# Two-layer diffusion trunk: attention, convolution, pooling and gating branches, then MLP

A Trainium2 kernel in Tile, and a series of changes to it. Each change is traced through the code, then its result is given.

For each of two layers the kernel normalises x, runs attention, convolution, pooling and spatial-gating branches on it, merges them through gates, and adds an MLP. Weight slabs arrive by `sp.dma_start` in the fixed `ORDER`, are split into high and low float32r parts, and feed three-term matmuls that accumulate in PSUM. `_weave` interleaves `attention` with `fill`, and inside `attention` the two `context` generators are advanced by `next` calls placed between score, transpose and value units. PE and SP issue in code order through `manual_schedule`, while act, vec and pool work is ordered by priority and by tracked accesses to tiles. Slots of each tag are recycled once the last access to a tile is done.

## The inputs

The reference program's inputs, by name, type and shape:

~~~text
x_prompt: float32 [1, 128, 1024]
x_sample: float32 [1, 512, 1024]
cache_k: float32 [1, 2, 128, 2, 64]
cache_v: float32 [1, 2, 128, 2, 64]
c: float32 [1, 1024]
c_ctx: float32 [1024]
w_mod: float32 [2, 1024, 6144]
b_mod: float32 [2, 6144]
norm1_g: float32 [2, 1024]
w_in: float32 [2, 1024, 3328]
q_norm_g: float32 [2, 64]
k_norm_g: float32 [2, 64]
conv_w: float32 [2, 31, 512]
conv_b: float32 [2, 512]
conv_ln_g: float32 [2, 512]
conv_ln_b: float32 [2, 512]
pool_w: float32 [2, 4, 128, 128]
pool_scale: float32 [2, 512]
sgu_norm_g: float32 [2, 512]
sgu_w: float32 [2, 4, 128, 128]
sgu_b: float32 [2, 4, 128]
w_branch: float32 [2, 4, 512, 1024]
w_gate: float32 [2, 1024, 4096]
b_gate: float32 [2, 4096]
w_out: float32 [2, 1024, 1024]
norm2_g: float32 [2, 1024]
w_mlp_in: float32 [2, 1024, 4096]
w_mlp_out: float32 [2, 4096, 1024]
final_norm_g: float32 [1024]
~~~

## The kernel

This version passes the check below.

~~~python
from contextlib import ExitStack, contextmanager
import numpy as np
import concourse.bass as bass
import concourse.tile as tile
from concourse import mybir
from concourse._compat import with_exitstack
F32 = mybir.dt.float32
F32R = mybir.dt.float32r
AF = mybir.ActivationFunctionType
ALU = mybir.AluOpType
AX = mybir.AxisListType
P = 128
D = 1024
KC = D // P
DEPTH = 2
SEQ = 128
LAT = 512
T = SEQ + LAT
TH = T // 2
PAST = 128
NH, NKV, HD = 8, 2, 64
HE = HD // 2
CONV_W, CONV_K = 512, 31
PADC = CONV_K // 2
CB = PADC + SEQ + PADC + LAT + PADC
CO = SEQ + PADC + LAT
NG = 4
WINDOWS = (2, 4, 8, 16)
PP = 8
PB = PP + SEQ + PP + LAT + PP
DFF = 4096
EPS = 1e-6
GRID_W = 64
CONV_LATER = 6000
DMA_AHEAD = 4
FILL = 0.7
TCARGS = dict(schedule_with_timeline_sim=True)
SEGS = ((0, SEQ, 1), (SEQ, T, 0))
HALVES = ((0, TH), (TH, T))
P0 = 512 - TH
BR_ORDER = (0, 3, 2, 1)
def _order():
    r = [("q", i) for i in range(4)] + [("k", 0), ("v", 0)] + [("a", i) for i in range(8)]
    gate = lambda b: [("g", b, m) for m in range(8)]
    branch = lambda b: [("b", b, m) for m in range(4)]
    r += gate(0) + [("sv", i) for i in range(4)] + branch(0) + [("u", i) for i in range(4)]
    r += gate(3) + [("p", i) for i in range(4)] + branch(3)
    r += gate(2) + branch(2) + gate(1) + branch(1)
    r += [("o", m) for m in range(8)] + [("i", 0, j) for j in range(8)]
    for b in range(4):
        if b < 3:
            r += [("i", b + 1, j) for j in range(8)]
        r += [("f", b, m) for m in range(8)]
    return r
ORDER = _order()
NS = len(ORDER)
C_BMOD, C_N1, C_N2, C_BG = 0, 48, 56, 64
C_CW, C_CB, C_LG, C_LB, C_PS = 96, 220, 224, 228, 232
C_QE, C_QO, C_KG, C_KS, C_FG = 236, 237, 238, 239, 240
NC = 248
def _f(x):
    return x.bitcast(F32)
def _run(g):
    try:
        while True:
            next(g)
    except StopIteration as e:
        return e.value
def _weave(main, other, ratio):
    live, due = [main, other], 0.0
    while live:
        due += ratio
        while main in live and (due >= 1 or other not in live):
            due -= 1
            if next(main, StopIteration) is StopIteration:
                live.remove(main)
        if other in live and next(other, StopIteration) is StopIteration:
            live.remove(other)
@with_exitstack
def trunk(ctx, tc, a, o):
    nc = tc.nc
    vec, act, pool, pe, sp = nc.vector, nc.scalar, nc.gpsimd, nc.tensor, nc.sync
    uid = [0]
    def nm(s):
        uid[0] += 1
        return f"{s}{uid[0]}"
    def opened(name):
        return tc.tile_pool(name=name, bufs=1, reuse_waits="tile")
    cst = ctx.enter_context(tc.tile_pool(name="cst", bufs=1))
    wp = ctx.enter_context(tc.tile_pool(name="wp", bufs=1))
    hp = ctx.enter_context(tc.tile_pool(name="hp", bufs=1))
    sm = ctx.enter_context(tc.tile_pool(name="sm", bufs=1))
    ctx.enter_context(tc.manual_schedule(engines={mybir.EngineType.PE, mybir.EngineType.SP}))
    def maker(p, tag, bufs, width):
        def mk(n=width, dt=F32, base=tag):
            return p.tile([P, n], dt, tag=tag, bufs=bufs, padded_shape=[P, width], name=nm(base))
        return mk
    hslot = maker(hp, "h", 16, T)
    gx = maker(hp, "gx", 8, T)
    tmp = maker(hp, "tmp", 6, CB)
    acc = []
    @contextmanager
    def banks(**bufs):
        with tc.tile_pool(name=nm("acc"), bufs=1, space=bass.MemoryType.PSUM, reuse_waits="tile") as p:
            acc.append((p, bufs))
            yield
            acc.pop()
    def psum(tag):
        p, bufs = acc[-1]
        return p.tile([P, 512 if tag in ("pt", "po") else 1024], F32, tag=tag, bufs=bufs[tag], name=nm(tag))
    def small(n, dt=F32):
        bufs = 16 if n == 1 else 6
        return sm.tile([P, n], dt, tag=f"sm{n}", bufs=bufs, name=nm("sm"))
    def const(n, name, dt=F32):
        return cst.tile([P, n], dt, tag=name, name=name)
    @contextmanager
    def later(n):
        save = tc.cur_priority
        tc.cur_priority = save + n
        yield
        tc.cur_priority = save
    ident, ones_d, ones_c, ones_q, ones_k = (const(P, n) for n in ("ident", "ones_d", "ones_c", "ones_q", "ones_k"))
    pfix = const(NG * 32, "pfix")
    epsc = const(4, "epsc")
    cvec = const(2 * KC, "cvec")
    silu = const(KC * 32, "silu")
    modc = [const(96, f"mod{l}") for l in range(DEPTH)]
    lcol = [const(NC, f"cols{l}") for l in range(DEPTH)]
    bgh = const(32, "bgh")
    cw = const(4 * CONV_K, "cw")
    sp.dma_start(out=cvec, in_=a["cvec"])
    x = [gx(base="x") for _ in range(KC)]
    for c in range(KC):
        pool.dma_start(out=x[c], in_=a["x"][c])
    for l in range(DEPTH):
        pool.dma_start(out=lcol[l], in_=a["cols"][l])
    for t, n in ((ident, "ident"), (ones_q, "ones_q"), (ones_k, "ones_k"), (pfix, "pfix")):
        pool.dma_start(out=t, in_=a[n])
    for n, e in enumerate((EPS, HD * EPS)):
        vec.memset(epsc[:, n:n + 1], e)
    eps1, eps_q = (epsc[:, n:n + 1] for n in range(2))
    vec.memset(ones_d, 1.0 / D)
    vec.memset(ones_c, 1.0 / CONV_W)
    vec.memset(silu, 0.0)
    sv3 = silu.rearrange("p (k m) -> p k m", m=32)
    th, t2 = small(2 * KC), small(2 * KC)
    act.activation(th, cvec, AF.Tanh, scale=0.5)
    vec.scalar_tensor_tensor(t2, th, 1.0, cvec, ALU.add, ALU.mult)
    vec.tensor_scalar(sv3[:, :, 0:2], t2.rearrange("p (k s) -> p k s", s=2), 0.5, None, ALU.mult)
    qd = [tc.dram_tile([NH, 4, HE, T], F32, name=f"qd{l}") for l in range(DEPTH)]
    kd = [tc.dram_tile([2, P, T], F32, name=f"kd{l}") for l in range(DEPTH)]
    xd = tc.dram_tile([KC, P, T], F32, name="xd")
    order = [(l, s) for l in range(DEPTH) for s in range(NS)]
    nxt = {"dma": 0, "split": 0, "use": 0}
    raws, ready = {}, {}
    split_on = [vec]
    def raw_tile():
        return wp.tile([P, 1024], F32, tag="raw", bufs=3, name=nm("raw"))
    def split(src, mk, n, eng=None, mkl=None):
        h, lo = mk(n, F32R, "h"), (mkl or mk)(n, F32R, "l")
        act.activation(h, src, AF.Copy)
        (eng or vec).tensor_tensor(lo, src, _f(h), ALU.subtract)
        return h, lo
    wh_, wl_ = maker(wp, "wh", 3, 1024), maker(wp, "wl", 3, 1024)
    def advance(i):
        last = len(order) - 1
        while nxt["dma"] <= min(i + DMA_AHEAD, last):
            l, s = order[nxt["dma"]]
            r = raw_tile()
            sp.dma_start(out=r, in_=a["slabs"][l, s])
            raws[nxt["dma"]] = r
            nxt["dma"] += 1
        while nxt["split"] <= min(i + 2, last):
            n = nxt["split"]
            ready[n] = split(raws.pop(n), wh_, 1024, split_on[0], wl_)
            nxt["split"] += 1
    def use(*key):
        i = nxt["use"]
        assert ORDER[order[i][1]] == key, (key, ORDER[order[i][1]])
        nxt["use"] += 1
        advance(i)
        return tuple(w.rearrange("p (k c) -> p k c", c=P) for w in ready.pop(i))
    def step(v, w, kk, xk, first, last):
        (wh, wl), (xh, xl) = w, xk
        for pi, (w_, x_) in enumerate(((wh, xh), (wh, xl), (wl, xh))):
            for c0, c1 in HALVES:
                pe.matmul(v[:, c0:c1], w_[:, kk, :], x_[:, c0:c1], start=first and pi == 0, stop=last and pi == 2)
    def mtile(w, acts, k0=0):
        v = psum("ps")[:, P0:P0 + T]
        for k, xk in enumerate(acts):
            step(v, w, k0 + k, xk, k == 0, k == len(acts) - 1)
            yield
        return v
    def mtiles(keys, acts):
        vs = [psum(t)[:, P0:P0 + T] for t in ("ps", "ps", "sc")]
        ws = [use(*key) for key in keys]
        for k, xk in enumerate(acts):
            for v, w in zip(vs, ws):
                step(v, w, k, xk, k == 0, k == len(acts) - 1)
            yield
        return vs
    def mm3(dst, w, xk, first, last):
        (wh, wl), (xh, xl) = w, xk
        pe.matmul(dst, wh, xh, start=first, stop=False)
        pe.matmul(dst, wh, xl, start=False, stop=False)
        pe.matmul(dst, wl, xh, start=False, stop=last)
    def rstd_from(v, n, eps_t, eps, mk):
        r, u = mk(n, F32, "r"), mk(n, F32, "u")
        act.activation(r, v, AF.Abs_reciprocal_sqrt, bias=eps_t)
        vec.scalar_tensor_tensor(u, r, -0.5, r, ALU.mult, ALU.mult)
        vec.scalar_tensor_tensor(u, v, eps, u, ALU.add, ALU.mult)
        vec.scalar_tensor_tensor(r, u, 1.5, r, ALU.add, ALU.mult)
        return r
    def colsum(ones, src, n=T):
        hn = (n + 1) // 2
        v = psum("sc")[:, 512 - hn:512 - hn + n]
        for c0, c1 in ((0, hn), (hn, n)):
            pe.matmul(v[:, c0:c1], ones, src[:, c0:c1], start=True, stop=True)
        return v
    def sumsq(acc, xk, n, mk):
        q = mk(n, F32, "sq")
        act.activation(q, xk, AF.Square)
        if acc is None:
            return q
        vec.tensor_tensor(acc, acc, q, ALU.add)
        return acc
    def mod3(l, v):
        return modc[l].rearrange("p (v c s) -> p v c s", v=6, s=2)[:, v]
    def mod_steps(l, g):
        loads = [(k, j) for k in range(KC) for j in range(2)]
        got = {}
        def fetch(n):
            if n < len(loads):
                k, j = loads[n]
                got[n] = raw_tile()
                sp.dma_start(out=got[n], in_=a["w_mod"][l, k * P:(k + 1) * P, (2 * g + j) * D:(2 * g + j + 1) * D])
        fetch(0)
        yield
        t = psum("pt")
        for n, (k, j) in enumerate(loads):
            fetch(n + 1)
            r = got.pop(n)
            for hh in range(2):
                q = 2 * j + hh
                pe.matmul(t[32 * q:32 * q + 32], sv3[:, k, :], r[:, hh * 512:(hh + 1) * 512], start=k == 0, stop=k == KC - 1)
            yield
        rows = tmp(512)
        act.activation(rows, t, AF.Copy)
        yield
        tr = psum("pt")
        for nb in range(4):
            pe.transpose(tr[:, nb * P:(nb + 1) * P], rows[:, nb * P:(nb + 1) * P], ident)
        tv = tr.rearrange("p (n q m) -> p q n m", q=4, m=32)
        bm = lcol[l][:, C_BMOD:C_BMOD + 48].rearrange("p (v c) -> p v c", v=6)
        for q in range(4):
            v, c0 = 2 * g + q // 2, (q % 2) * 4
            vec.tensor_tensor(mod3(l, v)[:, c0:c0 + 4, :], tv[:, q, :, 0:2],
                              bm[:, v, c0:c0 + 4, None].to_broadcast([P, 4, 2]), ALU.add)
        yield
    side = []
    def tick():
        while side:
            if next(side[0], StopIteration) is not StopIteration:
                return
            side.pop(0)
    def flush():
        while side:
            tick()
    def scale_of(l, v, cg):
        s3 = small(2 * KC).rearrange("p (c s) -> p c s", s=2)
        vec.scalar_tensor_tensor(s3, mod3(l, v), 1.0, lcol[l][:, cg:cg + KC, None].to_broadcast([P, KC, 2]), ALU.add, ALU.mult)
        return s3
    def normed(ss, av, bv):
        r = rstd_from(colsum(ones_d, ss), T, eps1, EPS, tmp)
        out = []
        for c in range(KC):
            h0 = tmp(T)
            h, lo = hslot(T, F32R), hslot(T, F32R)
            for c0, c1, s in SEGS:
                vec.scalar_tensor_tensor(h0[:, c0:c1], x[c][:, c0:c1], av[:, c, s:s + 1], r[:, c0:c1], ALU.mult, ALU.mult)
            for c0, c1, s in SEGS:
                act.activation(h[:, c0:c1], h0[:, c0:c1], AF.Identity, bias=bv[:, c, s:s + 1])
            for c0, c1, s in SEGS:
                vec.scalar_tensor_tensor(lo[:, c0:c1], h0[:, c0:c1], bv[:, c, s:s + 1], _f(h)[:, c0:c1], ALU.add, ALU.subtract)
            out.append((h, lo))
        return out
    def qk(l, h, ap):
        lc = lcol[l]
        pt_ = maker(ap, "p", 8, T)
        rC, rS = gx(), gx()
        pool.dma_start(out=rC, in_=a["rope"][0])
        pool.dma_start(out=rS, in_=a["rope"][1])
        pr, sq = {}, {}
        def take_q(i, v):
            grp, e = divmod(i, 2)
            pr[i] = tmp(T)
            act.activation(pr[i], v, AF.Copy, scale=lc[:, (C_QE, C_QO)[e]:(C_QE, C_QO)[e] + 1])
            sq[grp] = sumsq(sq.get(grp), v, T, pt_)
        def rope_q(grp):
            r = rstd_from(colsum(ones_q, sq[grp]), T, eps_q, HD * EPS, pt_)
            cr, sr = gx(), gx()
            vec.tensor_tensor(cr, rC, r, ALU.mult)
            vec.tensor_tensor(sr, rS, r, ALU.mult)
            for e in range(2):
                m1, m2 = gx(), gx()
                vec.tensor_tensor(m1, pr[2 * grp], (cr, sr)[e], ALU.mult)
                vec.tensor_tensor(m2, pr[2 * grp + 1], (sr, cr)[e], ALU.mult)
                vec.tensor_tensor(m1, m1, m2, (ALU.subtract, ALU.add)[e])
                for part, y in enumerate(split(m1, pt_, T)):
                    pool.dma_start(out=qd[l][4 * grp:4 * grp + 4, 2 * part + e], in_=_f(y))
        for i, v in enumerate((yield from mtiles([("q", 0), ("q", 1), ("q", 2)], h))):
            take_q(i, v)
        v = yield from mtile(use("q", 3), h)
        take_q(3, v)
        rope_q(0)
        v = yield from mtile(use("k", 0), h)
        kp, kq = tmp(T), tmp(T)
        ss = sumsq(None, v, T, pt_)
        act.activation(kp, v, AF.Copy)
        rope_q(1)
        v = yield from mtile(use("v", 0), h)
        r = rstd_from(colsum(ones_k, ss), T, eps1, EPS, pt_)
        vec.tensor_tensor(kp, kp, r, ALU.mult)
        for b in range(2):
            pool.dma_start(out=kq[64 * b:64 * b + 64], in_=kp[64 - 64 * b:128 - 64 * b])
        vec.scalar_tensor_tensor(kp, kp, lc[:, C_KG:C_KG + 1], rC, ALU.mult, ALU.mult)
        pool.dma_start(out=o["nk"][l], in_=kp[:, 0:SEQ])
        vec.scalar_tensor_tensor(kq, kq, lc[:, C_KS:C_KS + 1], rS, ALU.mult, ALU.mult)
        vec.tensor_tensor(kp[0:64], kp[0:64], kq[0:64], ALU.subtract)
        vec.tensor_tensor(kp[64:128], kp[64:128], kq[64:128], ALU.add)
        for part, y in enumerate(split(kp, pt_, T)):
            pool.dma_start(out=kd[l][part], in_=_f(y))
        ks = [[ap.tile([P, T + PAST], F32R, tag="kk", bufs=4, name=nm("kk")) for _ in range(2)] for _ in range(NKV)]
        for kv in range(NKV):
            ck = tmp(PAST)
            pool.dma_start(out=ck, in_=a["ck"][l, kv])
            act.activation(ks[kv][0][:, T:], ck, AF.Copy)
            vec.tensor_tensor(ks[kv][1][:, T:], ck, _f(ks[kv][0])[:, T:], ALU.subtract)
            for part in range(2):
                src = kd[l][part].rearrange("(e v i) t -> v e i t", e=2, v=2)[kv]
                for rep in range(2):
                    pool.dma_start(out=_f(ks[kv][part])[64 * rep:64 * rep + 64, 0:T], in_=src)
        vf = tmp(T)
        act.activation(vf, v, AF.Copy)
        pool.dma_start(out=o["nv"][l], in_=vf[:, 0:SEQ])
        vt = ap.tile([P, 6 * 256], F32R, tag="vt", bufs=1, name=nm("vt"))
        v5, f5 = (z.rearrange("p (b v q d) -> p b v q d", b=6, v=2, q=2) for z in (vt, _f(vt)))
        cv = tmp(P)
        pool.dma_start(out=cv, in_=a["cv"][l])
        c3 = cv.rearrange("p (v d) -> p v d", v=2)
        for kv in range(NKV):
            act.activation(v5[:, 5, kv, 0, :], c3[:, kv, :], AF.Copy)
            vec.tensor_tensor(v5[:, 5, kv, 1, :], c3[:, kv, :], f5[:, 5, kv, 0, :], ALU.subtract)
        def v_rows():
            pt = psum("sc")
            for b in range(5):
                pe.transpose(pt[:, b * P:(b + 1) * P], vf[:, b * P:(b + 1) * P], ident)
            pv = pt[:, 0:T].rearrange("p (b v d) -> p b v d", b=5, v=2)
            for kv in range(NKV):
                act.activation(v5[:, 0:5, kv, 0, :], pv[:, :, kv, :], AF.Copy)
                vec.tensor_tensor(v5[:, 0:5, kv, 1, :], pv[:, :, kv, :], f5[:, 0:5, kv, 0, :], ALU.subtract)
        return ks, vt.rearrange("p (b v m) -> p b v m", b=6, v=2), v_rows
    def attention(l, ks, vt, ap, bo):
        pt_ = maker(ap, "p", 8, T)
        hmk, lmk = maker(ap, "pth", 2, 512), maker(ap, "ptl", 2, 512)
        qt_ = maker(ap, "q", 3, 512)
        parts, halves = {}, {}
        def scores(hd, qt, q):
            v = psum("sc")[:, P0:P0 + T]
            lq = q[:, qt * P:(qt + 1) * P]
            for pi, kk in enumerate(ks[hd // 4]):
                for c0, c1 in HALVES:
                    pe.matmul(v[:, c0:c1], lq, kk[:, SEQ + c0:SEQ + c1], start=pi == 0, stop=pi == 1)
            nmax, s_, p_ = small(1), small(1), pt_()
            vec.tensor_reduce(nmax, v, axis=AX.X, op=ALU.max, negate=True)
            act.activation(p_, v, AF.Exp, bias=nmax, accum_out=s_)
            vec.reciprocal(s_, s_)
            vec.tensor_scalar(p_, p_, s_, None, ALU.mult)
            parts[hd, qt] = p_
        def turn(hd, j):
            pt = psum("pt")
            for qt in range(4):
                pe.transpose(pt[:, qt * P:(qt + 1) * P], parts[hd, qt][:, j * P:(j + 1) * P], ident)
            halves[hd, j] = split(pt, hmk, 512, None, lmk)
        def values(hd, j):
            if j == 0:
                parts["po"] = psum("po")
            po = parts["po"]
            for pi in range(2):
                pe.matmul(po, vt[:, 1 + j, hd // 4, :], halves[hd, j][pi], start=j == 0 and pi == 0, stop=j == 4 and pi == 1)
            if j == 4:
                merge(po, 0, T - SEQ, hd, SEQ)
        def merge(po, b0, n, hd, c0):
            hf = slice(64 * (hd % 2), 64 * (hd % 2) + 64)
            t = tmp(512)
            act.activation(t[0:64, 0:n], po[64:128, b0:b0 + n], AF.Copy)
            s_ = tmp(512)
            vec.tensor_tensor(s_[hf, 0:n], po[0:64, b0:b0 + n], t[0:64, 0:n], ALU.add)
            bh, bl = bo[hd // 2]
            act.activation(bh[hf, c0:c0 + n], s_[hf, 0:n], AF.Copy)
            last[0] = vec.tensor_tensor(bl[hf, c0:c0 + n], s_[hf, 0:n], _f(bh)[hf, c0:c0 + n], ALU.subtract).ins
        def context(kv):
            kh, kl = ks[kv]
            q = qt_(512, F32R)
            pool.dma_start(out=_f(q).rearrange("p (h t) -> p h t", h=4),
                           in_=qd[l][4 * kv:4 * kv + 4].rearrange("h e i t -> (e i) h t")[:, :, 0:SEQ])
            v = psum("sc")[:, 0:512]
            for i in range(4):
                for pi, kk in enumerate((kh, kl)):
                    pe.matmul(v[:, i * P:(i + 1) * P], q[:, i * P:(i + 1) * P], kk[:, 0:SEQ], start=pi == 0, stop=pi == 1)
            v3 = v.rearrange("p (h t) -> p h t", h=4)
            nmax, s_, p_ = small(4), small(4), tmp(512)
            vec.tensor_reduce(nmax, v3, axis=AX.X, op=ALU.max, negate=True)
            for i in range(4):
                act.activation(p_[:, i * P:(i + 1) * P], v[:, i * P:(i + 1) * P], AF.Exp, bias=nmax[:, i:i + 1], accum_out=s_[:, i:i + 1])
            vec.reciprocal(s_, s_)
            p3 = p_.rearrange("p (h t) -> p h t", h=4)
            vec.tensor_tensor(p3, p3, s_[:, :, None].to_broadcast([P, 4, P]), ALU.mult)
            yield
            pt = psum("pt")
            for i in range(4):
                pe.transpose(pt[:, i * P:(i + 1) * P], p_[:, i * P:(i + 1) * P], ident)
            pp = split(pt, hmk, 512, None, lmk)
            yield
            po = psum("po")
            for pi in range(2):
                pe.matmul(po, vt[:, 0, kv, :], pp[pi], start=pi == 0, stop=pi == 1)
            for i in range(4):
                merge(po, i * P, P, 4 * kv + i, 0)
        def fetch(hd):
            q = qt_(512, F32R)
            pool.dma_start(out=_f(q), in_=qd[l].rearrange("h e i t -> h (e i) t")[hd, :, SEQ:T])
            return q
        side_units = {4: context(0), 6: context(1)}
        q = fetch(0)
        for hd in range(NH + 1):
            nq = fetch(hd + 1) if hd + 1 < NH else None
            for u in ("S0", "T0", "S1", "T1", "V0", "S2", "T2", "V1", "S3", "T3", "V2", "T4", "V3", "V4"):
                i = int(u[1])
                if u[0] == "S" and hd < NH:
                    scores(hd, i, q)
                elif u[0] == "T" and hd:
                    turn(hd - 1, i)
                elif u[0] == "V" and hd:
                    values(hd - 1, i)
                else:
                    continue
                yield
                if hd in side_units and u in ("T0", "T3", "V4"):
                    next(side_units[hd], None)
                    yield
            q = nq
    def conv_in(l, c, h, cv):
        g = yield from mtile(use("a", 2 * c), h)
        t = tmp(T)
        act.activation(t, g, AF.Tanh, scale=0.5)
        v = yield from mtile(use("a", 2 * c + 1), h)
        b = cv(CB)
        for p0, p1 in ((0, PADC), (PADC + SEQ, 2 * PADC + SEQ), (CB - PADC, CB)):
            pool.memset(b[:, p0:p1], 0.0)
        for c0, c1, b0 in ((0, SEQ, PADC), (SEQ, T, 2 * PADC + SEQ)):
            vec.scalar_tensor_tensor(b[:, b0:b0 + c1 - c0], t[:, c0:c1], 1.0, v[:, c0:c1], ALU.add, ALU.mult)
        return b
    def conv_taps(l, c, b, cv):
        y = cv(CO)
        vec.tensor_scalar(y, b[:, 0:CO], cw[:, c * CONV_K:c * CONV_K + 1], lcol[l][:, C_CB + c:C_CB + c + 1], ALU.mult, ALU.add)
        for j in range(1, CONV_K):
            vec.scalar_tensor_tensor(y, b[:, j:j + CO], cw[:, c * CONV_K + j:c * CONV_K + j + 1], y, ALU.mult, ALU.add)
        return y
    def conv_out(l, ys, bo, mk):
        lc = lcol[l]
        s = mk(CO)
        vec.tensor_tensor(s, ys[0], ys[1], ALU.add)
        for y in ys[2:]:
            vec.tensor_tensor(s, s, y, ALU.add)
        yield
        m = colsum(ones_c, s, CO)
        ss = None
        for y in ys:
            vec.tensor_tensor(y, y, m, ALU.subtract)
            ss = sumsq(ss, y, CO, mk)
        yield
        r = rstd_from(colsum(ones_c, ss, CO), CO, eps1, EPS, mk)
        hg = small(2 * NG)
        vec.tensor_scalar(hg, lc[:, C_LG:C_LG + 2 * NG], 0.5, None, ALU.mult)
        for c, y in enumerate(ys):
            vec.tensor_tensor(y, y, r, ALU.mult)
            t = mk(CO)
            act.activation(t, y, AF.Tanh, scale=hg[:, c:c + 1], bias=hg[:, NG + c:NG + c + 1])
            vec.tensor_scalar(y, y, hg[:, c:c + 1], hg[:, NG + c:NG + c + 1], ALU.mult, ALU.add)
            z = mk(T)
            for c0, c1, b0 in ((0, SEQ, 0), (SEQ, T, SEQ + PADC)):
                n = c1 - c0
                vec.scalar_tensor_tensor(z[:, c0:c1], t[:, b0:b0 + n], 1.0, y[:, b0:b0 + n], ALU.add, ALU.mult)
            bo.append(split(z, bslot[0], T))
    def gelu2(v, n):
        q, t = tmp(n), tmp(n)
        act.activation(q, v, AF.Square)
        vec.tensor_scalar(q, q, 0.044715, 1.0, ALU.mult, ALU.add)
        vec.tensor_tensor(q, q, v, ALU.mult)
        act.activation(t, q, AF.Tanh, scale=float(np.sqrt(2.0 / np.pi)))
        vec.scalar_tensor_tensor(q, t, 1.0, v, ALU.add, ALU.mult)
        return q
    def sgu_v(l, h, mk):
        ac = [psum(t) for t in ("sc", "pt", "po", "ps")]
        dst = [ac[0][:, 0:512], ac[0][:, 512:1024], ac[1], ac[2], ac[3][:, 0:512]]
        gr, sb, wr = mk(512), mk(512), mk(512)
        for t, n in ((gr, "sgu_g"), (wr, "sgu_w"), (sb, "sgu_b")):
            pool.dma_start(out=t, in_=a[n][l])
        sw = split(wr, mk, 512)
        for s in range(4):
            wh, wl = (w.rearrange("p k c -> p (k c)") for w in use("sv", s))
            for b in range(5):
                for kk in range(2):
                    k = 2 * s + kk
                    hh, hl = (z[:, b * P:(b + 1) * P] for z in h[k])
                    ws = slice(kk * 512, (kk + 1) * 512)
                    for pi, (x_, w_) in enumerate(((hh, wh), (hh, wl), (hl, wh))):
                        pe.matmul(dst[b], x_, w_[:, ws], start=k == 0 and pi == 0, stop=k == KC - 1 and pi == 2)
                yield
        vs, s_ = [], small(5)
        for b in range(5):
            q = gelu2(dst[b], 512)
            g, t = mk(512), tmp(512)
            vec.tensor_copy(g, q)
            act.activation(t, q, AF.Square, accum_out=s_[:, b:b + 1])
            vs.append(g)
        vec.tensor_scalar(s_, s_, 1.0 / CONV_W, 4 * EPS, ALU.mult, ALU.add)
        r, u = small(5), small(5)
        act.activation(r, s_, AF.Abs_reciprocal_sqrt)
        vec.scalar_tensor_tensor(u, r, -0.5, r, ALU.mult, ALU.mult)
        vec.tensor_tensor(u, u, s_, ALU.mult)
        vec.scalar_tensor_tensor(r, u, 1.5, r, ALU.add, ALU.mult)
        vn = []
        for b in range(5):
            vec.scalar_tensor_tensor(vs[b], vs[b], r[:, b:b + 1], gr, ALU.mult, ALU.mult)
            vn.append(split(vs[b], mk, 512))
        return vn, sw, sb
    def sgu_out(g, vn, sw, sb, h):
        v = yield from mtile(use("u", g), h)
        us = gelu2(v, T)
        t = psum("sc")
        cs = slice(g * P, (g + 1) * P)
        for b in range(5):
            mm3(t[:, b * P:(b + 1) * P], tuple(z[:, cs] for z in vn[b]), tuple(z[:, cs] for z in sw), True, True)
        y = tmp(T)
        y3, t3 = (z.rearrange("p (b i) -> p b i", i=P) for z in (y, t[:, 0:T]))
        vec.tensor_tensor(y3, t3, sb[:, None, cs].to_broadcast([P, 5, P]), ALU.add)
        last[0] = vec.scalar_tensor_tensor(y, y, 0.5, us, ALU.mult, ALU.mult).ins
        return split(y, bslot[0], T)
    def pool_in(g, h, mk):
        v = yield from mtile(use("p", g), h)
        b = tmp(PB)
        for p0, p1 in ((0, PP), (PP + SEQ, 2 * PP + SEQ), (PB - PP, PB)):
            pool.memset(b[:, p0:p1], 0.0)
        parts = ((0, SEQ, PP), (SEQ, T, 2 * PP + SEQ))
        for c0, c1, b0 in parts:
            act.activation(b[:, b0:b0 + c1 - c0], v[:, c0:c1], AF.Copy)
        w = WINDOWS[g]
        cur, n, st = b, PB, 1
        bufs = [tmp(PB), tmp(PB)]
        while st < w:
            n -= st
            nx = bufs[0]
            vec.tensor_tensor(nx[:, 0:n], cur[:, 0:n], cur[:, st:st + n], ALU.add)
            cur, st = nx, 2 * st
            bufs.reverse()
        off = PP - w // 2
        fx = pfix[:, g * 32:(g + 1) * 32]
        for f0, b0 in ((0, 0), (8, SEQ - 8), (16, SEQ + PP), (24, SEQ + PP + LAT - 8)):
            pool.tensor_tensor(cur[:, off + b0:off + b0 + 8], cur[:, off + b0:off + b0 + 8], fx[:, f0:f0 + 8], ALU.mult)
        z = tmp(T)
        for c0, c1, b0 in parts:
            o0 = b0 - PP + off
            vec.scalar_tensor_tensor(z[:, c0:c1], cur[:, o0:o0 + c1 - c0], 1.0 / w, b[:, b0:b0 + c1 - c0], ALU.mult, ALU.subtract)
        return split(z, mk, T)
    def pool_out(l, zs, pw):
        out = []
        for g in range(NG):
            v = yield from mtile([w.rearrange("p (g d) -> p g d", g=NG) for w in pw], [zs[g]], k0=g)
            h, lo = bslot[0](T, F32R), bslot[0](T, F32R)
            sc = lcol[l][:, C_PS + g:C_PS + g + 1]
            act.activation(h, v, AF.Copy, scale=sc)
            vec.scalar_tensor_tensor(lo, v, sc, _f(h), ALU.mult, ALU.subtract)
            out.append((h, lo))
        return out
    def gate(bi, m, h, gs):
        v = yield from mtile(use("g", bi, m), h)
        g = gx()
        act.activation(g, v, AF.Tanh, scale=0.5, bias=bgh[:, bi * 8 + m:bi * 8 + m + 1])
        gs.append(g)
    def branch(bi, gs, br, merged, mg):
        for mp in range(4):
            w = use("b", bi, mp)
            for m in (2 * mp, 2 * mp + 1):
                v = yield from mtile(w, br, k0=4 * (m % 2))
                if merged[m] is None:
                    merged[m] = mg()
                    vec.scalar_tensor_tensor(merged[m], gs[m], 1.0, v, ALU.add, ALU.mult)
                else:
                    vec.scalar_tensor_tensor(gs[m], gs[m], 1.0, v, ALU.add, ALU.mult)
                    pool.tensor_tensor(merged[m], merged[m], gs[m], ALU.add)
                tick()
    def gates(bi, h):
        gs = []
        for m in range(KC):
            _run(gate(bi, m, h, gs))
            tick()
        return gs
    def residual(xc, v, gv, c):
        for c0, c1, s in SEGS:
            vec.scalar_tensor_tensor(xc[:, c0:c1], v[:, c0:c1], gv[:, c, s:s + 1], xc[:, c0:c1], ALU.mult, ALU.add)
    bslot, last = [None], [None]
    ss = None
    for c in range(KC):
        ss = sumsq(ss, x[c], T, tmp)
    main = ExitStack()
    main.enter_context(banks(ps=2, sc=1, pt=1, po=1))
    side.append(mod_steps(0, 0))
    flush()
    for l in range(DEPTH):
        lc = lcol[l]
        h = normed(ss, scale_of(l, 1, C_N1), mod3(l, 0))
        vec.tensor_scalar(bgh, lc[:, C_BG:C_BG + 32], 0.5, None, ALU.mult)
        vec.tensor_scalar(cw, lc[:, C_CW:C_CW + 4 * CONV_K], 0.5, None, ALU.mult)
        split_on[0] = pool
        with opened(f"mx{l}") as mx:
            bslot[0] = maker(mx, "bo", 8, T)
            cv = maker(mx, "cv", 5, CB)
            merged, gs, ys = [None] * KC, [], []
            with opened(f"at{l}") as ap:
                ks, vt, v_rows = _run(qk(l, h, ap))
                for c in range(2):
                    ys.append(_run(conv_in(l, c, h, cv)))
                v_rows()
                at = [(bslot[0](T, F32R), bslot[0](T, F32R)) for _ in range(4)]
                def fill():
                    for c in range(2, 4):
                        ys.append((yield from conv_in(l, c, h, cv)))
                    for m in range(KC):
                        yield from gate(0, m, h, gs)
                main.close()
                with banks(ps=1, sc=1, pt=3, po=1):
                    _weave(fill(), attention(l, ks, vt, ap, at), FILL)
                main.enter_context(banks(ps=2, sc=1, pt=1, po=1))
            with opened(f"mg{l}") as mgp:
                mg = maker(mgp, "mg", 8, T)
                with opened(f"sg{l}") as gp:
                    mk = maker(gp, "v", 15, 512)
                    vn, sw, sb = _run(sgu_v(l, h, mk))
                    _run(branch(0, gs, at, merged, mg))
                    sg = [_run(sgu_out(g, vn, sw, sb, h)) for g in range(NG)]
                with later(CONV_LATER), tc.issue_after(last[0]):
                    ys = [conv_taps(l, c, b, cv) for c, b in enumerate(ys)]
                side.extend([mod_steps(l, 1), mod_steps(l, 2)])
                gs = gates(3, h)
                with opened(f"pl{l}") as gp:
                    mk = maker(gp, "z", 8, T)
                    zs = [_run(pool_in(g, h, mk)) for g in range(NG)]
                    wmk = maker(gp, "pw", 3, 512)
                    wr = wmk(512)
                    pool.dma_start(out=wr, in_=a["pool_w"][l])
                    pw = split(wr, wmk, 512)
                    _run(branch(3, gs, sg, merged, mg))
                    gs = gates(2, h)
                    po = _run(pool_out(l, zs, pw))
                    _run(branch(2, gs, po, merged, mg))
                with opened(f"co{l}") as gp:
                    co = []
                    steps = conv_out(l, ys, co, maker(gp, "c", 8, CO))
                    next(steps)
                    gs = []
                    for m in range(KC):
                        _run(gate(1, m, h, gs))
                        tick()
                        if m in (0, 2):
                            next(steps, None)
                    _run(branch(1, gs, co, merged, mg))
                flush()
                g1 = small(2 * KC).rearrange("p (c s) -> p c s", s=2)
                vec.tensor_scalar(g1, mod3(l, 2), 0.5, None, ALU.mult)
                x = [gx(base="x") for _ in range(KC)]
                for c in range(KC):
                    pool.dma_start(out=x[c], in_=(a["x"] if l == 0 else xd)[c])
                mh = [split(m, hslot, T) for m in merged]
        split_on[0] = vec
        ss = None
        for m in range(KC):
            residual(x[m], _run(mtile(use("o", m), mh)), g1, m)
            ss = sumsq(ss, x[m], T, tmp)
        h = normed(ss, scale_of(l, 4, C_N2), mod3(l, 3))
        with opened(f"ml{l}") as mp:
            fslot = maker(mp, "f", 32, T)
            def relu2(v):
                r = tmp(T)
                act.activation(r, v, AF.Relu)
                vec.tensor_tensor(r, r, r, ALU.mult)
                return split(r, fslot, T)
            def mlp_in(b):
                out = []
                if b == 0:
                    out += [relu2(v) for v in _run(mtiles([("i", 0, j) for j in range(3)], h))]
                for j in range(len(out), 8):
                    out.append(relu2(_run(mtile(use("i", b, j), h))))
                return out
            f = mlp_in(0)
            if l + 1 < DEPTH:
                side.append(mod_steps(l + 1, 0))
            ss = None
            for b in range(4):
                fn = mlp_in(b + 1) if b < 3 else None
                for m in range(KC):
                    residual(x[m], _run(mtile(use("f", b, m), f)), mod3(l, 5), m)
                    tick()
                    if b == 3:
                        ss = sumsq(ss, x[m], T, tmp)
                        if l + 1 < DEPTH:
                            pool.dma_start(out=xd[m], in_=x[m])
                f = fn
        flush()
    r = rstd_from(colsum(ones_d, ss), T, eps1, EPS, tmp)
    main.close()
    for c in range(KC):
        y = tmp(T)
        vec.scalar_tensor_tensor(y, x[c], lcol[0][:, C_FG + c:C_FG + c + 1], r, ALU.mult, ALU.mult)
        sp.dma_start(out=o["y"][c], in_=y)
def _kslab(w):
    k = w.shape[0] // P
    return w.reshape(k, P, w.shape[1]).transpose(1, 0, 2).reshape(P, -1)
def _slab(key, w):
    kind, i2 = key[0], 2 * np.arange(HE)
    o1 = NH * HD
    o2 = o1 + P
    o3 = o2 + P
    o4 = o3 + 2 * CONV_W
    o5 = o4 + 512
    if kind == "g":
        c = key[1] * D + key[2] * P
        return _kslab(w["w_gate"][:, c:c + P])
    if kind == "b":
        return np.concatenate([_kslab(w["w_branch"][key[1]][:, m * P:(m + 1) * P]) for m in (2 * key[2], 2 * key[2] + 1)], axis=1)
    if kind == "o":
        return _kslab(w["w_out"][:, key[1] * P:(key[1] + 1) * P])
    if kind == "i":
        c = key[1] * 1024 + key[2] * P
        return _kslab(w["w_mlp_in"][:, c:c + P])
    if kind == "f":
        return _kslab(w["w_mlp_out"][key[1] * 1024:(key[1] + 1) * 1024, key[2] * P:(key[2] + 1) * P])
    n = key[1]
    if kind == "sv":
        return _kslab(w["w_in"][2 * n * P:(2 * n + 2) * P, o5 + 512:o5 + 1024])
    cols = {
        "q": lambda: np.concatenate([h * HD + i2 + n % 2 for h in range(4 * (n // 2), 4 * (n // 2) + 4)]),
        "k": lambda: np.concatenate([o1 + kv * HD + i2 + e for e in range(2) for kv in range(2)]),
        "v": lambda: np.arange(o2, o3),
        "a": lambda: o3 + (CONV_W if n % 2 == 0 else 0) + (n // 2) * P + np.arange(P),
        "p": lambda: o4 + n * P + np.arange(P),
        "u": lambda: o5 + n * P + np.arange(P),
    }[kind]()
    return _kslab(w["w_in"][:, cols])
def _slabs(w):
    return np.stack([_slab(k, w) for k in ORDER])
def _col(v):
    return np.asarray(v).reshape(-1, P).T
def _cols(l, i):
    t = np.zeros((P, NC), np.float32)
    t[:, C_BMOD:C_BMOD + 48] = _col(i["b_mod"][l])
    t[:, C_N1:C_N1 + 8] = _col(i["norm1_g"][l])
    t[:, C_N2:C_N2 + 8] = _col(i["norm2_g"][l])
    t[:, C_BG:C_BG + 32] = _col(i["b_gate"][l])
    t[:, C_CW:C_CW + 124] = i["conv_w"][l].reshape(CONV_K, 4, P).transpose(2, 1, 0).reshape(P, -1)
    t[:, C_CB:C_CB + 4] = _col(i["conv_b"][l])
    t[:, C_LG:C_LG + 4] = _col(i["conv_ln_g"][l])
    t[:, C_LB:C_LB + 4] = _col(i["conv_ln_b"][l])
    t[:, C_PS:C_PS + 4] = _col(i["pool_scale"][l])
    qg, kg = i["q_norm_g"][l], i["k_norm_g"][l]
    t[:, C_QE] = np.tile(qg[0::2], 4)
    t[:, C_QO] = np.tile(qg[1::2], 4)
    t[:, C_KG] = np.concatenate([kg[0::2]] * 2 + [kg[1::2]] * 2)
    t[:, C_KS] = np.concatenate([kg[1::2]] * 2 + [kg[0::2]] * 2)
    t[:, C_FG:C_FG + 8] = _col(i["final_norm_g"])
    return t
def _shape_constants():
    n = np.arange(LAT)
    inv = np.float32(10000.0) ** (-np.arange(0, HE, 2, dtype=np.float32) / np.float32(HE))
    ang = np.concatenate([(n // GRID_W).astype(np.float32)[:, None] * inv,
                          (n % GRID_W).astype(np.float32)[:, None] * inv], axis=1)
    rope = np.zeros((2, P, T), np.float32)
    rope[0, :, :SEQ] = 1.0
    rope[0, :, SEQ:] = np.tile(np.cos(ang).T, (4, 1))
    rope[1, :, SEQ:] = np.tile(np.sin(ang).T, (4, 1))
    fix = np.ones((P, NG, 32), np.float32)
    for g, w in enumerate(WINDOWS):
        for f0, n_, t0 in ((0, SEQ, 0), (8, SEQ, SEQ - 8), (16, LAT, 0), (24, LAT, LAT - 8)):
            t = np.arange(t0, t0 + 8)
            cnt = np.clip(t - w // 2 + w, 0, n_) - np.clip(t - w // 2, 0, n_)
            fix[:, g, f0:f0 + 8] = (w / cnt).astype(np.float32)
    p = np.arange(P)
    oq = (p[:, None] // 32 == p[None] // 32).astype(np.float32)
    ok = ((p[:, None] // 32) % 2 == (p[None] // 32) % 2).astype(np.float32) / HD
    return {"rope": rope, "pfix": fix.reshape(P, -1), "ones_q": oq, "ones_k": ok, "ident": np.eye(P, dtype=np.float32)}
def _arrays(i):
    x = np.concatenate([i["x_prompt"][0].T, i["x_sample"][0].T], axis=1)
    r = {"x": x.reshape(KC, P, T)}
    r["cvec"] = np.stack([_col(i["c"][0]), _col(i["c_ctx"])], axis=2).reshape(P, -1)
    r["w_mod"] = i["w_mod"]
    ws = ("w_in", "w_gate", "w_branch", "w_out", "w_mlp_in", "w_mlp_out")
    r["slabs"] = np.stack([_slabs({k: i[k][l] for k in ws}) for l in range(DEPTH)])
    r["cols"] = np.stack([_cols(l, i) for l in range(DEPTH)])
    ck = i["cache_k"][0].transpose(0, 2, 3, 1).reshape(DEPTH, NKV, HE, 2, PAST).transpose(0, 1, 3, 2, 4)
    r["ck"] = np.concatenate([ck, ck], axis=2).reshape(DEPTH, NKV, P, PAST)
    r["cv"] = i["cache_v"][0].reshape(DEPTH, PAST, P)
    r["sgu_g"] = np.repeat(i["sgu_norm_g"][:, None, :], P, axis=1)
    r["sgu_w"] = i["sgu_w"].transpose(0, 3, 1, 2).reshape(DEPTH, P, 512)
    r["sgu_b"] = np.repeat(i["sgu_b"].reshape(DEPTH, 1, 512), P, axis=1)
    r["pool_w"] = i["pool_w"].transpose(0, 2, 1, 3).reshape(DEPTH, P, 512)
    r.update(_shape_constants())
    return {k: np.ascontiguousarray(v) for k, v in r.items()}
_OUTS = {"y": (KC, P, T), "nk": (DEPTH, P, SEQ), "nv": (DEPTH, P, SEQ)}
def kernel(**inputs):
    import concourse.bacc as _bacc
    from concourse.bass_utils import run_bass_kernel_spmd as _run
    arrays = {f"in_{k}": v for k, v in _arrays({k: np.asarray(v) for k, v in inputs.items()}).items()}
    nc = _bacc.Bacc("TRN2", target_bir_lowering=False, num_devices=1)
    a = {k[3:]: nc.dram_tensor(k, v.shape, mybir.dt.from_np(v.dtype), kind="ExternalInput").ap() for k, v in arrays.items()}
    o = {k: nc.dram_tensor(f"out_{k}", s, F32, kind="ExternalOutput").ap() for k, s in _OUTS.items()}
    with tile.TileContext(nc, **TCARGS) as tc:
        trunk(tc, a, o)
    r = _run(nc, [arrays], core_ids=[0]).results[0]
    y = r["out_y"].reshape(D, T).T
    nk = r["out_nk"].reshape(DEPTH, 2, NKV, HE, SEQ).transpose(0, 4, 2, 3, 1).reshape(1, DEPTH, SEQ, NKV, HD)
    nv = r["out_nv"].reshape(DEPTH, NKV, HD, SEQ).transpose(0, 3, 1, 2)[None]
    return y[None, :SEQ], y[None, SEQ:], nk, nv
~~~

## The check

Each version is built for the chip and then run in the instruction-level simulator with its race detector on. The run must end, and the outputs must be finite and agree with the reference within bounds. A version can fail by a data race (a PSUM bank conflict among them), a semaphore race, a deadlock, NaN or inf, wrong values, a read of memory that it has not written, or a refusal by the build. The simulator fills memory that was never written with NaN and refuses most reads of bytes that still belong to an earlier tile. Tile gives a tile its slot at its first write; tiles of one tag take their slots in the order in which the code first writes them, while other ready work may be reordered; a deadlock over slots is found when the kernel is built.

## Change 1, to the kernel above

~~~diff
--- before.py
+++ after.py
@@ -408,6 +408,7 @@
             for i in range(4):
                 for pi, kk in enumerate((kh, kl)):
                     pe.matmul(v[:, i * P:(i + 1) * P], q[:, i * P:(i + 1) * P], kk[:, 0:SEQ], start=pi == 0, stop=pi == 1)
+            yield
             v3 = v.rearrange("p (h t) -> p h t", h=4)
             nmax, s_, p_ = small(4), small(4), tmp(512)
             vec.tensor_reduce(nmax, v3, axis=AX.X, op=ALU.max, negate=True)
@@ -417,16 +418,19 @@
             p3 = p_.rearrange("p (h t) -> p h t", h=4)
             vec.tensor_tensor(p3, p3, s_[:, :, None].to_broadcast([P, 4, P]), ALU.mult)
             yield
+            yield
             pt = psum("pt")
             for i in range(4):
                 pe.transpose(pt[:, i * P:(i + 1) * P], p_[:, i * P:(i + 1) * P], ident)
             pp = split(pt, hmk, 512, None, lmk)
+            yield
             yield
             po = psum("po")
             for pi in range(2):
                 pe.matmul(po, vt[:, 0, kv, :], pp[pi], start=pi == 0, stop=pi == 1)
             for i in range(4):
                 merge(po, i * P, P, 4 * kv + i, 0)
+            yield
         def fetch(hd):
             q = qt_(512, F32R)
             pool.dma_start(out=_f(q), in_=qd[l].rearrange("h e i t -> h (e i) t")[hd, :, SEQ:T])
@@ -546,7 +550,7 @@
         y = tmp(T)
         y3, t3 = (z.rearrange("p (b i) -> p b i", i=P) for z in (y, t[:, 0:T]))
         vec.tensor_tensor(y3, t3, sb[:, None, cs].to_broadcast([P, 5, P]), ALU.add)
-        last[0] = vec.scalar_tensor_tensor(y, y, 0.5, us, ALU.mult, ALU.mult).ins
+        vec.scalar_tensor_tensor(y, y, 0.5, us, ALU.mult, ALU.mult)
         return split(y, bslot[0], T)
     def pool_in(g, h, mk):
         v = yield from mtile(use("p", g), h)
@@ -562,7 +566,7 @@
         while st < w:
             n -= st
             nx = bufs[0]
-            vec.tensor_tensor(nx[:, 0:n], cur[:, 0:n], cur[:, st:st + n], ALU.add)
+            pool.tensor_tensor(nx[:, 0:n], cur[:, 0:n], cur[:, st:st + n], ALU.add)
             cur, st = nx, 2 * st
             bufs.reverse()
         off = PP - w // 2
@@ -643,6 +647,8 @@
                 with banks(ps=1, sc=1, pt=3, po=1):
                     _weave(fill(), attention(l, ks, vt, ap, at), FILL)
                 main.enter_context(banks(ps=2, sc=1, pt=1, po=1))
+            with later(CONV_LATER), tc.issue_after(last[0]):
+                ys = [conv_taps(l, c, b, cv) for c, b in enumerate(ys)]
             with opened(f"mg{l}") as mgp:
                 mg = maker(mgp, "mg", 8, T)
                 with opened(f"sg{l}") as gp:
@@ -650,8 +656,6 @@
                     vn, sw, sb = _run(sgu_v(l, h, mk))
                     _run(branch(0, gs, at, merged, mg))
                     sg = [_run(sgu_out(g, vn, sw, sb, h)) for g in range(NG)]
-                with later(CONV_LATER), tc.issue_after(last[0]):
-                    ys = [conv_taps(l, c, b, cv) for c, b in enumerate(ys)]
                 side.extend([mod_steps(l, 1), mod_steps(l, 2)])
                 gs = gates(3, h)
                 with opened(f"pl{l}") as gp:
~~~

The change adds four yields to context, keeping the three next calls per side unit, moves conv_taps ahead of the sgu block, stops sgu_out setting last[0], and puts pool_in's window adds on pool. Two things are to be checked: whether the calls at T0, T3 and V4 carry context through its last merge, and whether last[0] holds this layer's merge instruction when conv_taps is traced.

With the added lines `context` holds six yields: one after the score matmuls, two after the normalisation, two after `split`, one at the end. `if hd in side_units and u in ("T0", "T3", "V4"):` makes three `next` calls, at hd 4 for one unit and hd 6 for the other. The first stops after the score matmuls, the second runs the softmax, and the third moves only from one yield to the adjacent one. The transposes, the `po` matmuls and `merge(po, i * P, P, 4 * kv + i, 0)` are therefore never traced.

`last[0]` is set by `merge` inside `values(7, 4)` at hd 8, before `conv_taps` is traced, so that handle belongs to this layer.

The only merges left are `merge(po, 0, T - SEQ, hd, SEQ)`, which write columns 128 to 639 of the tiles in `at`. `branch(0, gs, at, merged, mg)` begins with `x_[:, c0:c1]` over columns 0 to 319 of the first high tile. Columns 0 to 127 there were never written, and the read fails.

Verdict: it reads memory that it has not written, or goes out of bounds.

Result: the version read memory that it had not written, or went out of bounds.

~~~text
RuntimeError: Attempt to read data for sbuf tensor bo173_1059 (id: 175) accessed memory that's partially uninitialized
~~~

## Change 2, to the kernel above

~~~diff
--- before.py
+++ after.py
@@ -562,7 +562,7 @@
         while st < w:
             n -= st
             nx = bufs[0]
-            vec.tensor_tensor(nx[:, 0:n], cur[:, 0:n], cur[:, st:st + n], ALU.add)
+            pool.tensor_tensor(nx[:, 0:n], cur[:, 0:n], cur[:, st:st + n], ALU.add)
             cur, st = nx, 2 * st
             bufs.reverse()
         off = PP - w // 2
@@ -643,6 +643,8 @@
                 with banks(ps=1, sc=1, pt=3, po=1):
                     _weave(fill(), attention(l, ks, vt, ap, at), FILL)
                 main.enter_context(banks(ps=2, sc=1, pt=1, po=1))
+            with later(CONV_LATER), tc.issue_after(last[0]):
+                ys = [conv_taps(l, c, b, cv) for c, b in enumerate(ys)]
             with opened(f"mg{l}") as mgp:
                 mg = maker(mgp, "mg", 8, T)
                 with opened(f"sg{l}") as gp:
@@ -650,8 +652,6 @@
                     vn, sw, sb = _run(sgu_v(l, h, mk))
                     _run(branch(0, gs, at, merged, mg))
                     sg = [_run(sgu_out(g, vn, sw, sb, h)) for g in range(NG)]
-                with later(CONV_LATER), tc.issue_after(last[0]):
-                    ys = [conv_taps(l, c, b, cv) for c, b in enumerate(ys)]
                 side.extend([mod_steps(l, 1), mod_steps(l, 2)])
                 gs = gates(3, h)
                 with opened(f"pl{l}") as gp:
~~~

The change moves the conv_taps calls from after sgu_out to just after attention, and issues pool_in's window adds on pool instead of vec. Two things are to be checked: whether conv_taps, issued after the merge instruction in last[0], gets its cv slots without a cycle, and whether nx and cur are SBUF tiles whose pool adds are ordered with their act and vec accesses.

Tag `cv` has 5 slots, and the four `b` tiles from `conv_in` take four. The `y` of channel 0 takes the fifth; its 31 vec instructions read only that `b`, `y` itself, `cw` and `lcol`. After the last tap `b` of channel 0 has no reader left, so the `y` of channel 1 takes its slot, and so on. `last[0]` holds the subtraction in `merge` from `values(7, 4)`, traced earlier, which uses `tmp` and `bo` slots and never `cv`. The edge from `issue_after` thus points only backwards, and no slot closes a circle.

In `pool_in`, `b` and both tiles in `bufs` come from `tmp`, a tag of the SBUF pool `hp`. The PSUM tile `v` is read only by `act.activation`, so pool touches no PSUM. The three memsets and two copies fill all 664 columns of `b`, and `n` falls at most to 649 while the last slice ends at 648. Each add reads and writes tracked tiles, so these accesses order it after the memsets and copies and before the edge products and the vec read into `z`.

Verdict: it passes the check.

Result: the version passed the check.

## Change 3, on top of change 2

~~~diff
--- before.py
+++ after.py
@@ -427,6 +427,7 @@
                 pe.matmul(po, vt[:, 0, kv, :], pp[pi], start=pi == 0, stop=pi == 1)
             for i in range(4):
                 merge(po, i * P, P, 4 * kv + i, 0)
+            yield
         def fetch(hd):
             q = qt_(512, F32R)
             pool.dma_start(out=_f(q), in_=qd[l].rearrange("h e i t -> h (e i) t")[hd, :, SEQ:T])
@@ -446,8 +447,9 @@
                 else:
                     continue
                 yield
-                if hd in side_units and u in ("T0", "T3", "V4"):
-                    next(side_units[hd], None)
+                if hd in side_units and i % 2 == 0:
+                    if next(side_units[hd], StopIteration) is StopIteration:
+                        del side_units[hd]
                     yield
             q = nq
     def conv_in(l, c, h, cv):
@@ -546,7 +548,7 @@
         y = tmp(T)
         y3, t3 = (z.rearrange("p (b i) -> p b i", i=P) for z in (y, t[:, 0:T]))
         vec.tensor_tensor(y3, t3, sb[:, None, cs].to_broadcast([P, 5, P]), ALU.add)
-        last[0] = vec.scalar_tensor_tensor(y, y, 0.5, us, ALU.mult, ALU.mult).ins
+        vec.scalar_tensor_tensor(y, y, 0.5, us, ALU.mult, ALU.mult)
         return split(y, bslot[0], T)
     def pool_in(g, h, mk):
         v = yield from mtile(use("p", g), h)
~~~

The change adds a closing yield to context, advances side units after every even-numbered unit until they are exhausted, and stops sgu_out storing into last[0]. Two things are to be checked: whether the pth and ptl slots that context's split takes can be released in PE order alongside turn and values, and whether context's po is first written when values holds no open po.

Tags `pth` and `ptl` have 2 slots each. At hd 4 the test `i % 2 == 0` calls `next` after S0, T0 and V0. S0 runs the score matmuls and softmax of `context`. At T0, `turn(3, 0)` takes the first pair of slots and `context` takes the second in its `split`. The split of `turn(3, 1)` waits, but its transposes need only one of three `pt` slots, and `values(3, 0)` at V0 then reads and frees the first pair. Those slots circulate.

At V0, `parts["po"] = psum("po")` is first written by `values(3, 0)`, and `po` has 1 slot. It is released only after `merge`, called when `j == 4`, in `values(3, 4)`. The third `next`, directly after V0, resumes `context` at its own `po = psum("po")`, and its matmul is the first write of a second tile.

PE keeps code order. The matmul of `context` waits for the slot; the slot waits for `values(3, 4)`; the matmuls of `values(3, 1)` to `values(3, 4)` stand behind the waiting matmul. Nothing on PE can move, which is a deadlock.

Verdict: it deadlocks.

Result: the version deadlocked.

~~~text
DeadlockException: Deadlock detected!
Tile h371_1881 (needed by I-1883, InstActivation from kernel.py::161) is waiting for a slot of tag 'wh' of pool 'wp' (bufs=3); all of that tag's slots are held by h266_1414, h298_1559, h331_1711.
Tile raw407_2037 (needed by I-2038, InstDMACopy from kernel.py::170) is waiting for a slot of tag 'raw' of pool 'wp' (bufs=3); all of that tag's slots are held by raw297_1557, raw330_1709, raw370_1879.
Tile q426_2139 (needed by I-2140, InstDMACopy from kernel.py::433) is waiting for a slot of tag 'q' of pool 'at0' (bufs=3); all of that tag's slots are held by q284_1514, q324_1689, q386_1958.
Tile po353_1809 (needed by I-1810, InstMatmult from kernel.py::427) is waiting for a slot of tag 'po' of pool 'acc181' (bufs=1); all of that tag's slots are held by po352_1806.
[cut]
~~~

## Change 4, on top of change 2

This one passes the check and is taken as given; a later change starts from it.

~~~diff
--- before.py
+++ after.py
@@ -546,7 +546,7 @@
         y = tmp(T)
         y3, t3 = (z.rearrange("p (b i) -> p b i", i=P) for z in (y, t[:, 0:T]))
         vec.tensor_tensor(y3, t3, sb[:, None, cs].to_broadcast([P, 5, P]), ALU.add)
-        last[0] = vec.scalar_tensor_tensor(y, y, 0.5, us, ALU.mult, ALU.mult).ins
+        vec.scalar_tensor_tensor(y, y, 0.5, us, ALU.mult, ALU.mult)
         return split(y, bslot[0], T)
     def pool_in(g, h, mk):
         v = yield from mtile(use("p", g), h)
~~~

## Change 5, on top of change 4

~~~diff
--- before.py
+++ after.py
@@ -417,6 +417,7 @@
             p3 = p_.rearrange("p (h t) -> p h t", h=4)
             vec.tensor_tensor(p3, p3, s_[:, :, None].to_broadcast([P, 4, P]), ALU.mult)
             yield
+            yield
             pt = psum("pt")
             for i in range(4):
                 pe.transpose(pt[:, i * P:(i + 1) * P], p_[:, i * P:(i + 1) * P], ident)
~~~

The change inserts one more yield in context, between the softmax normalisation and the transposes into pt. Two things are to be checked: whether the next calls at T0, T3 and V4 suffice to run context through its final merge, and whether all of bo's columns 0 to SEQ are written before branch reads them.

`context` now has three yields: two adjacent ones after the normalisation and one after `split`. Per unit `next(side_units[hd], None)` is called three times, at T0, T3 and V4 of hd 4 or hd 6. T0 runs the score matmuls and the softmax up to the first yield. T3 resumes and stops at once on the second. V4 runs the transposes into `pt` and the `split`, then stops on the third. At the next `hd` the key differs, so no fourth call follows, and `po = psum("po")`, its two matmuls and the four `merge` calls are never traced.

The tiles in `at` get their columns from two sources. `merge(po, 0, T - SEQ, hd, SEQ)` in `values` covers columns 128 to 639. `merge(po, i * P, P, 4 * kv + i, 0)` in `context` is the only writer of columns 0 to 127, for all eight heads. `branch(0, gs, at, merged, mg)` starts with `step` at k 0, whose first matmul reads columns 0 to 319 of the high tile of `at[0]`. Its first 128 columns were never written, so the read is refused.

Verdict: it reads memory that it has not written, or goes out of bounds.

Result: the version read memory that it had not written, or went out of bounds.

~~~text
RuntimeError: Attempt to read data for sbuf tensor bo173_1059 (id: 175) accessed memory that's partially uninitialized
~~~

## Change 6, to the kernel above

~~~diff
--- before.py
+++ after.py
@@ -546,7 +546,7 @@
         y = tmp(T)
         y3, t3 = (z.rearrange("p (b i) -> p b i", i=P) for z in (y, t[:, 0:T]))
         vec.tensor_tensor(y3, t3, sb[:, None, cs].to_broadcast([P, 5, P]), ALU.add)
-        last[0] = vec.scalar_tensor_tensor(y, y, 0.5, us, ALU.mult, ALU.mult).ins
+        vec.scalar_tensor_tensor(y, y, 0.5, us, ALU.mult, ALU.mult)
         return split(y, bslot[0], T)
     def pool_in(g, h, mk):
         v = yield from mtile(use("p", g), h)
@@ -562,7 +562,7 @@
         while st < w:
             n -= st
             nx = bufs[0]
-            vec.tensor_tensor(nx[:, 0:n], cur[:, 0:n], cur[:, st:st + n], ALU.add)
+            pool.tensor_tensor(nx[:, 0:n], cur[:, 0:n], cur[:, st:st + n], ALU.add)
             cur, st = nx, 2 * st
             bufs.reverse()
         off = PP - w // 2
~~~

The change stops sgu_out from storing into last[0], so the later issue_after uses the value merge left, and issues pool_in's window adds on pool. Two things are to be checked: whether conv_taps can follow merge's instruction rather than sgu_out's without a cycle over cv slots, and whether the pool adds on cur and nx are ordered with the memsets, act copies and vec reads around them.

At `tc.issue_after(last[0])` the entry now holds the subtraction that `merge` issued in `values(7, 4)`, since `sgu_out` no longer overwrites it. That vec instruction is traced before all of `conv_taps` and needs `tmp` and `bo` slots only. `cv` has 5 slots: four hold the `b` tiles and the fifth takes the `y` of channel 0. Each later `y` takes the slot of the preceding channel's `b`, which only the finished taps read. The chain waits on nothing traced after it, so an earlier start on vec closes no circle.

In `pool_in`, `cur` and `nx` are `tmp` tiles in SBUF. Pool zeroes 24 columns of `b`, act copies 640, and together they cover the 664 that the first add reads. Between engines the tracked accesses give the first add a wait on the act copies, and give the vec read into `z` a wait on the pool products. Between pool instructions, too, the tracked accesses to these tiles order the first add after the memsets, each later add after the one before it, and the edge products after the last add.

Verdict: it passes the check.

Result: the version passed the check.
